# A change to a kernel

A Trainium2 kernel in Tile. Each change is traced through the code before it is run; then its result is given, and at the end why.

## The inputs

From the reference program:

~~~python
D_MODEL = 1024
BATCH = 1
SEQ = 2048
DEPTH = 1
MLA_HEADS = 4
MLA_NOPE = 128
MLA_ROPE = 64
MLA_V = 128
Q_LORA = D_MODEL // 4
KV_LORA = D_MODEL // 8
MLA_QK = MLA_NOPE + MLA_ROPE
MLA_WIDTH = MLA_HEADS * MLA_V
DIFF_HEADS = 4
DIFF_D = 64
DIFF_V = 2 * DIFF_D
DIFF_QK_WIDTH = DIFF_HEADS * 2 * DIFF_D
DIFF_WIDTH = DIFF_HEADS * DIFF_V
MIX_WIDTH = MLA_WIDTH + DIFF_WIDTH
IN_WIDTH = Q_LORA + KV_LORA + MLA_ROPE + 2 * DIFF_QK_WIDTH + DIFF_WIDTH
SPLITS = (Q_LORA, Q_LORA + KV_LORA, Q_LORA + KV_LORA + MLA_ROPE,
          Q_LORA + KV_LORA + MLA_ROPE + DIFF_QK_WIDTH,
          Q_LORA + KV_LORA + MLA_ROPE + 2 * DIFF_QK_WIDTH)
D_FF = 4 * D_MODEL
N_BUCKETS = 32
MAX_DISTANCE = 128
ROPE_THETA = 10000.0
EPS = 1e-6
Q_BLOCK = 128
kernel_name = "hybrid_mla_diffattn_encoder_layer"
_drawn_inputs = setup_inputs
def setup_inputs(seed: int = 0) -> dict:
    key = jax.random.key(seed)
    ks = jax.random.split(key, 24)
    f32 = jnp.float32
    def w(k, shape, fan_in):
        return jax.random.normal(k, shape, f32) * fan_in ** -0.5
    def gain(k, shape):
        return 1.0 + 0.02 * jax.random.normal(k, shape, f32)
    L = DEPTH
    return {
        "x": jax.random.normal(ks[0], (BATCH, SEQ, D_MODEL), f32),
        "attn_norm_w": gain(ks[1], (L, D_MODEL)),
        "w_in": w(ks[2], (L, D_MODEL, IN_WIDTH), D_MODEL),
        "q_a_norm_w": gain(ks[3], (L, Q_LORA)),
        "w_uq": w(ks[4], (L, Q_LORA, MLA_HEADS * MLA_QK), Q_LORA),
        "kv_a_norm_w": gain(ks[5], (L, KV_LORA)),
        "w_ukv": w(ks[6], (L, KV_LORA, MLA_HEADS * (MLA_NOPE + MLA_V)), KV_LORA),
        "mla_q_norm_w": gain(ks[7], (L, MLA_QK)),
        "mla_k_norm_w": gain(ks[8], (L, MLA_QK)),
        "diff_q_norm_w": gain(ks[9], (L, DIFF_D)),
        "diff_k_norm_w": gain(ks[10], (L, DIFF_D)),
        "lambda_q1": 0.1 * jax.random.normal(ks[11], (L, DIFF_D), f32),
        "lambda_k1": 0.1 * jax.random.normal(ks[12], (L, DIFF_D), f32),
        "lambda_q2": 0.1 * jax.random.normal(ks[13], (L, DIFF_D), f32),
        "lambda_k2": 0.1 * jax.random.normal(ks[14], (L, DIFF_D), f32),
        "diff_out_norm_w": gain(ks[15], (L, DIFF_V)),
        "w_out": w(ks[16], (L, MIX_WIDTH, D_MODEL), MIX_WIDTH),
        "mlp_norm_w": gain(ks[17], (L, D_MODEL)),
        "w_up": w(ks[18], (L, D_MODEL, D_FF), D_MODEL),
        "w_down": w(ks[19], (L, D_FF, D_MODEL), D_FF),
        "rel_bias": 0.5 * jax.random.normal(ks[20], (N_BUCKETS, DIFF_HEADS), f32),
    }
def setup_inputs(seed=0):
    import zlib
    import numpy as np
    out = dict(_drawn_inputs(seed))
    spreads = {}
    factors = {'q_a_norm_w': 8.0,
     'kv_a_norm_w': 8.0,
     'mla_q_norm_w': 8.0,
     'mla_k_norm_w': 8.0,
     'diff_q_norm_w': 4.787,
     'diff_k_norm_w': 4.698,
     'lambda_k2': 2.838,
     'diff_out_norm_w': 27.606,
     'mlp_norm_w': 9.249}
    for name, (base, spread) in spreads.items():
        noise = np.random.default_rng([zlib.crc32(name.encode()), seed]).standard_normal(out[name].shape)
        drawn = base * np.exp(spread * noise) if base else spread * noise
        out[name] = __import__('jax').numpy.asarray(drawn.astype(out[name].dtype))
    for name, factor in factors.items():
        out[name] = (out[name] * factor).astype(out[name].dtype)
    return out
~~~

## The kernel

This version passes the check below. Parts that the changes do not touch are left out, as marked.

~~~python
import math
import re
from contextlib import ExitStack
import numpy as np
import concourse.bass as bass
import concourse.tile as tile
from concourse import mybir
from concourse._compat import with_exitstack
F32 = mybir.dt.float32
F32R = mybir.dt.float32r
F16 = mybir.dt.float16
BF16 = mybir.dt.bfloat16
AF = mybir.ActivationFunctionType
ALU = mybir.AluOpType
AX = mybir.AxisListType.X
P = 128
S = 2048
D = 1024
NT = S // P
KD = D // P
CQ, CKV, RP = 256, 128, 64
GA = CQ + CKV + RP
IN_W = GA + 3 * 512
H = 4
FF = 4096
NFF = FF // P
EPS = 1e-6
LAM_INIT = 0.8 - 0.6 * math.exp(0.0)
SB, OB = 7, 1
QS = 2.0 ** 11
PS_ = 2.0 ** 12
VS = 2.0 ** 13
NPAIR = NFF // 2
GP = 2
PAIRS = {1: (0, 0), 2: (1, 1), 3: (6, 2), 4: (2, 6), 5: (3, 3), 6: (4, 4), 7: (5, 5)}
TOK = re.compile(r"([a-zA-Z]+?)(\d+)(['\"]?)(\d*)")
def _f(ap):
    return ap.bitcast(F32)
@with_exitstack
def encoder_layer(ctx: ExitStack, tc: tile.TileContext, a, out, stop=None):
    nc = tc.nc
    pool = ctx.enter_context(tc.tile_pool(name="sb", bufs=1))
    work = ctx.enter_context(tc.tile_pool(name="wk", bufs=1))
    psum = ctx.enter_context(tc.tile_pool(name="ps", bufs=1, space=bass.MemoryType.PSUM))
    drp = ctx.enter_context(tc.tile_pool(name="dr", bufs=1, space=bass.MemoryType.DRAM))
    const_pad = 48
    uid = [0]
    def nm(s):
        uid[0] += 1
        return f"{s}_{uid[0]}"
    BUFS = {"L": 7, "W": 22, "P": 8, "X4": 3, "N2": 6}
    def sb(tag, shape, dt=F32):
        return work.tile(shape, dt, tag=tag, name=nm(tag), bufs=BUFS[tag])
    def const(name, shape, dt=F32):
        return pool.tile(shape, dt, tag=name, name=name, bufs=1)
    def small(tag, shape, bufs=2, dt=F32):
        return pool.tile(shape, dt, tag=tag, name=nm(tag), bufs=bufs)
    turn = [0]
    def ps():
        turn[0] += 1
        return pso() if turn[0] % 8 == 0 else ps1()
    def ps1():
        return psum.tile([P, 512], F32, tag="D", name=nm("D"), bufs=SB)
    def pso():
        return psum.tile([P, 512], F32, tag="O", name=nm("O"), bufs=OB)
    def dram(name, shape, dt=F32):
        return drp.tile(shape, dt, tag=name, name=name)
    NOSYNC = mybir.DependencyInfo(mybir.DependencyClass.NoSync, mybir.DependencyReason.DATA)
    last = {}
    def ordered(ins):
        e = ins.ins.engine
        if e in last:
            tc.add_manual_dep(ins.ins, last[e].name, NOSYNC, reason="order")
        last[e] = ins.ins
    fence = {}
    def behind(*ins):
        for i in ins:
            f = fence.get(i.ins.engine)
            if f is not None:
                tc.add_manual_dep(i.ins, f.name, NOSYNC, reason="order")
    def set_fence(*ins):
        for i in ins:
            fence[i.ins.engine] = i.ins
    chain = [True]
    def dma(o, i):
        ins = nc.sync.dma_start(o, i)
        if chain[0]:
            ordered(ins)
    act = nc.scalar.activation
    mm = nc.tensor.matmul
    V = nc.vector
    G = nc.gpsimd
    def split(h, l, src, scale=None):
        hv = _f(h) if h.dtype == F32R else h
        if scale is None:
            return act(h, src, AF.Copy), V.tensor_tensor(l, src, hv, ALU.subtract)
        return act(h, src, AF.Copy, scale=scale), V.scalar_tensor_tensor(l, src, scale, hv, ALU.mult, ALU.subtract)
    def mm3(o, ah, al, bh, bl, first, last, more=False):
        return [
            mm(o, ah, bh, start=first, stop=False, skip_group_check=more),
            mm(o, ah, bl, start=False, stop=False, skip_group_check=more),
            mm(o, al, bh, start=False, stop=last, skip_group_check=more),
        ]
    def gscale(o, i, sc):
        return G.tensor_scalar(o, i, sc, 0.0, ALU.mult, ALU.add)
    root = []
    def rsqrt(o, d, tag, n):
        t = small(tag + "t", [P, n])
        u = small(tag + "u", [P, n])
        V.reciprocal(t, d)
        root.append(act(o, t, AF.Sqrt))
        V.tensor_tensor(u, o, o, ALU.mult)
        V.tensor_tensor(u, u, d, ALU.mult)
        V.tensor_scalar(u, u, -0.5, 1.5, ALU.mult, ALU.add)
        V.tensor_tensor(o, o, u, ALU.mult)
        return t
# ... lines 117 to 120 left out
    W_AT, W_QA, W_KV, W_ML, W_DO = 0, 8, 10, 11, 19
    def vec_setup():
        dma(wvec[:, W_QA : W_QA + 2], a["q_a_norm_w"].rearrange("o (k p) -> p (o k)", p=P))
        dma(wvec[:, W_KV : W_KV + 1], a["kv_a_norm_w"].rearrange("o (k p) -> p (o k)", p=P))
        dma(wvec[:, W_ML : W_ML + 8], a["mlp_norm_w"].rearrange("o (k p) -> p (o k)", p=P))
        dma(wvec[:, W_DO : W_DO + 1], a["diff_out_norm_w"].rearrange("o (k p) -> p (o k)", p=P))
# ... lines 127 to 135 left out
    NORMS = (("mla_q_norm_w", "mla_k_norm_w"), ("diff_q_norm_w", "diff_k_norm_w"))
    wr = []
    def attn_loads():
        wr.append(sb("N2", [P, 2, 256]))
        for j, (q, k) in enumerate(NORMS):
            n = (192, 64)[j]
            o = (0, 192)[j]
            dma(wr[0][:, 0, o : o + n], a[q].rearrange("o d -> (o d)").partition_broadcast(P))
            dma(wr[0][:, 1, o : o + n], a[k].rearrange("o d -> (o d)").partition_broadcast(P))
        dma(rb_b, a["rel_bias"].rearrange("b h -> (b h)").partition_broadcast(P))
# ... lines 146 to 189 left out
    hcD = [dram(f"hcD{i}", [P, 7, 2, 512], F16) for i in range(4)]
# ... lines 191 to 249 left out
    def load_wA():
        for q in range(4):
            raw = sb("P", [P, 2, GA])
            dma(raw, w_in[:, 2 * q : 2 * q + 2, 0:GA])
            wh = sb("W", [P, 2, GA], F32R)
            wl = sb("W", [P, 2, GA], F32R)
            for k in range(2):
                wA.append((wh[:, k, :], wl[:, k, :], raw[:, k, :]))
    def split_w(ws, w0):
        for k, (wh, wl, raw) in enumerate(ws):
            split(wh, wl, raw, wvec[:, w0 + k : w0 + k + 1])
    wU = []
    def load_wu():
        for src, n in ((a["w_uq"][0, 0:P, :], 768), (a["w_uq"][0, P : 2 * P, :], 768), (a["w_ukv"][0], D)):
            raw = sb("P", [P, n])
            dma(raw, src)
            wU.append((sb("W", [P, n], F32R), sb("W", [P, n], F32R), raw))
    wB, rawB = {}, {}
    def load_wB(g, q):
        raw = rawB[g, q] = sb("P" if 4 * g + q < 10 else "X4", [P, 2, 512])
        c0 = GA + 512 * g
        dma(raw, w_in[:, 2 * q : 2 * q + 2, c0 : c0 + 512])
# ... lines 272 to 274 left out
            w = sb("L", [P, 2, 2, 512], F32R)
# ... lines 276 to 295 left out
    def load_x(t):
        xt = sb("X4", [P, D])
        ins = nc.sync.dma_start(xt, x_ap[t])
        if chain[0]:
            ordered(ins)
        else:
            set_fence(ins)
        return xt
    def make_xT(xt):
        xh = sb("W", [P, KD, P], F32R)
        xl = sb("W", [P, KD, P], F32R)
        for hf in range(2):
            pt = ps()
            for k in range(4):
                c = 4 * hf + k
                nc.tensor.transpose(pt[:, k * P : (k + 1) * P], xt[:, c * P : (c + 1) * P], ident)
            v = pt.rearrange("p (k c) -> p k c", k=4)
            s = split(xh[:, 4 * hf : 4 * hf + 4, :], xl[:, 4 * hf : 4 * hf + 4, :], v)
            set_fence(*s)
        return xh, xl
    def junk(n):
        return sb("N2", [P, n], BF16)
# ... lines 318 to 320 left out
        act(junk(D), xt, AF.Square, accum_out=st[:, 0:1])
# ... lines 322 to 336 left out
        cT = sb("X4", [P, 2, 3, P], F32R)
# ... lines 338 to 357 left out
        zq = sb("W", [P, H, 192])
# ... lines 359 to 368 left out
        kr2 = sb("W", [P, 2, 512])
# ... lines 370 to 386 left out
        rs = small("rsA", [P, 12])
# ... lines 388 to 393 left out
        tq = tm[:, 0:H, :]
# ... lines 395 to 413 left out
    def weigh(v, c0, c1):
        w = wrow[:, c0:c1].unsqueeze(1).to_broadcast([P, v.shape[1], c1 - c0])
        G.tensor_tensor(v, v, w, ALU.mult)
    def flat(v):
        return v.rearrange("p a b c -> p (a b c)")
    def sweepA_keys(t, zq, kp, rot):
        tok = slice(t * P, (t + 1) * P)
        st = sb("N2", [P, H, 2, P], F16)
        split(st[:, :, 0], st[:, :, 1], kp, QS)
        dma(flat(kA[tok]), flat(st))
        st = sb("N2", [P, H, 2, RP], F16)
        split(st[:, :, 0], st[:, :, 1], rot, QS)
        dma(kR[tok].rearrange("t h c -> t (h c)"), flat(st))
    def sweepA_queries(t, zq, kp, rot):
        tok = slice(t * P, (t + 1) * P)
        weigh(zq, 0, 192)
        st = sb("N2", [P, H, 2, P], F16)
        split(st[:, :, 0], st[:, :, 1], zq[:, :, 0:P])
        dma(qA[tok, :, 0:2, :].rearrange("t h i c -> t h (i c)"), st.rearrange("p h i c -> p h (i c)"))
        st = sb("N2", [P, H, 2, 2, RP], F16)
        split(st[:, :, 0], st[:, :, 1], zq[:, :, P:192].unsqueeze(2).to_broadcast([P, H, 2, RP]))
        dma(qA[tok, :, 2:4, :].rearrange("t h i c -> t h (i c)"), st.rearrange("p h i g c -> p h (i g c)"))
# ... lines 436 to 456 left out
        rs = small("rsB", [P, 8])
# ... lines 458 to 477 left out
    TAIL = S - 3 * P
# ... lines 479 to 481 left out
    def keys(d, h):
        if d == 0:
            parts = [(("n", 0), kA[:, h, 0]), (("n", 1), kA[:, h, 1]), ("r", kR[:, h])]
        else:
            parts = [(("ab"[j % 2], j // 2), kB[:, h, j]) for j in range(4)]
        for n, src in parts:
            t = kv[d, h][n] = sb("W", [P, S], F16)
            yield t, src
    def turn_in(o, src):
        return nc.sync.dma_start_transpose(o, src)
    def load_band(h):
        b = kv[1, h]["band"] = sb("N2", [P, 384])
        dma(b, bandD[h][127 : 127 + 128 * 511].rearrange("(p j) -> p j", j=511)[:, 0:384])
    def load_cols(tiles, c0, c1):
        for t, src in tiles:
            turn_in(t[:, c0:c1].unsqueeze(1), src[c0:c1])
    def raw_v(d, h, q, tag):
        src = vD[d][:, h * P : (h + 1) * P].rearrange("(k p) d -> p k d", p=P)
        raw = sb(tag, [P, 8, P])
        behind(nc.sync.dma_start(raw, src[:, 8 * q : 8 * q + 8, :]))
        return raw
    def split_v(d, h, sl, raw):
        v = sb("W", [P, 8, 2, P], F16)
        split(v[:, :, 0, :], v[:, :, 1, :], raw, vsc[:, 4 * d + h : 4 * d + h + 1])
        sl.setdefault("v", []).append(v)
    def load_q(d, h, g):
        c = slice(512 * g, 512 * g + 512)
        q = sb("X4", [P, 4, 512], F16)
        behind(turn_in(q, (qA, qB)[d][c, h].rearrange("t j c -> t (j c)")))
        return q
    def tile_of(t):
        return (t - 1) % NT
# ... lines 514 to 524 left out
    def split_group(g):
        for q in range(4 if (g, 0) not in wB else 0):
            split_wB(g, q)
    def lower(t):
        if t < NT:
            fr[t] = sweepA_front(xs.pop(t), xT[t])
# ... lines 531 to 606 left out
        def __init__(self, passes, sg, lns, qt, band, sm):
            self.passes, self.sg, self.lns, self.qt, self.band, self.sm = passes, sg, lns, qt, band, sm
            self.nmx = small("nmx", [P, 8], 4)
            self.n = 0
            self.ch = []
            self.p = []
        def scores(self, c):
            s = ps1()
            kc = slice(512 * c, 512 * c + 512)
            for j, (st, mv) in enumerate(self.passes):
                ordered(mm(s, st, mv[:, kc], start=j == 0, stop=j == len(self.passes) - 1))
            self.ch.append(s)
# ... lines 619 to 632 left out
        def shift(self):
            self.nm = small("nm1", [P, 1], 4)
            ordered(V.tensor_reduce(self.nm, self.nmx[:, 0 : self.n], AX, ALU.max, negate=True))
            ordered(V.tensor_scalar(self.nm, self.nm, self.sg, self.lns, ALU.mult, ALU.add))
        def exp(self, c):
            if c % 2 == 0:
                self.p.append(sb("P", [P, 1024]))
            o = self.p[-1][:, 512 * (c % 2) : 512 * (c % 2) + 512]
            last_exp[:] = [act(o, self.ch[c], AF.Exp, bias=self.nm, scale=self.sg, accum_out=self.sm[:, c : c + 1])]
            ordered(last_exp[0])
    class Step:
        def __init__(self, h, qt, q, sl):
# ... lines 645 to 664 left out
            self.hl, self.pT, self.o = [None] * 2, [None] * 2, [None] * 2
        def sums(self, d):
            s1, r = self.s1[d], self.r[d]
            ordered(V.tensor_reduce(s1, self.sm[d], AX, ALU.add))
            ordered(V.reciprocal(r, s1))
            if d:
                self.cc = small("cc", [P, 1], 3)
                ordered(V.scalar_tensor_tensor(self.cc, s1[:, 0:1], neglam, r[:, 1:2], ALU.mult, ALU.mult))
        def rows(self, d):
            r = self.r[d]
            ordered(G.tensor_tensor(r[:, 0:1], r[:, 0:1], vin[:, H * d + self.h : H * d + self.h + 1], ALU.mult))
        def diff(self, hf):
            p1, p2 = self.soft[1].p[hf], self.soft[2].p[hf]
            ordered(V.scalar_tensor_tensor(p1, p2, self.cc, p1, ALU.mult, ALU.add))
        def hi(self, d, hf):
            if hf == 0:
                self.hl[d] = sb("L", [P, 2, S], F16)
            o = self.hl[d][:, 0, 1024 * hf : 1024 * hf + 1024]
            if d:
                ordered(act(o, self.soft[d].p[hf], AF.Copy))
            else:
                ordered(gscale(o, self.soft[d].p[hf], 1.0))
        def lo(self, d, hf):
            c = slice(1024 * hf, 1024 * hf + 1024)
            hl = self.hl[d]
            ordered(G.tensor_tensor(hl[:, 1, c], self.soft[d].p[hf], hl[:, 0, c], ALU.subtract))
        def transpose(self, d):
            self.pT[d] = sb("L", [P, 2 * NT, P], F16)
            set_fence(nc.sync.dma_start_transpose(self.pT[d], self.hl[d].rearrange("p i k -> p (i k)")))
        def pv(self, d, part, parts):
            if part == 0:
                self.o[d] = pso()
            od = self.o[d][:, 0:P]
            n = NT // parts
            for kb in range(part * n, part * n + n):
                v = self.sl[d]["v"][kb // 8][:, kb % 8]
                hT_, lT_ = self.pT[d][:, kb, :], self.pT[d][:, NT + kb, :]
                ordered(mm(od, hT_, v[:, 0], start=kb == 0, stop=False))
                ordered(mm(od, hT_, v[:, 1], start=False, stop=False))
                ordered(mm(od, lT_, v[:, 0], start=False, stop=kb == NT - 1))
        def store(self, d):
            ob = sb("N2", [P, P])
            ordered(act(ob, self.o[d][:, 0:P], AF.Copy, scale=self.r[d][:, 0:1]))
            dma(oD[self.qt][:, 4 * d + self.h, :], ob)
    PROG = """
# ... lines 710 to 741 left out
    OS = 2.0 ** 9
    def raw_wo(k):
        raw = sb("W", [P, D])
        behind(nc.sync.dma_start(raw, a["w_out"][0, k * P : (k + 1) * P, :]))
        return raw
    def spread(x):
        b = sb("N2", [P, P])
        V.tensor_copy(b, x.to_broadcast([P, P]))
        return b
    def across(o, b, floor=1e-30, pt=None):
        pt = ps1() if pt is None else pt
        ordered(mm(pt[:, 0:P], b, ident, start=True, stop=True))
        V.tensor_reduce(o, pt[:, 0:P], AX, ALU.max)
        V.tensor_scalar(o, o, floor, None, ALU.max)
    def wo_stat(k, raw):
        behind(V.tensor_reduce(wmx[:, k : k + 1], raw, AX, ALU.max, apply_absolute_value=True))
    wob = []
    def wo_front():
        behind(V.tensor_copy(fac[:, 0:H], vin[:, 0:H]))
        V.tensor_scalar(fac[:, H:KD], wf.to_broadcast([P, H]), 1.0 / OS, None, ALU.mult)
        V.tensor_tensor(womx, wmx, fac, ALU.mult)
        V.tensor_reduce(wot[:, 0:1], womx, AX, ALU.max, apply_absolute_value=True)
        wob.append(spread(wot[:, 0:1]))
    def wo_scale():
        across(wot[:, 0:1], wob.pop())
        V.reciprocal(wot[:, 1:2], wot[:, 0:1])
        V.tensor_scalar(wsc, fac, wot[:, 1:2], 2.0 ** 14, ALU.mult, ALU.mult)
        V.tensor_scalar(kin, wot[:, 0:1], 2.0 ** -14, None, ALU.mult)
    def split_wo(k, raw):
        w = sb("W", [P, 2, D], F16)
        behind(*split(w[:, 0], w[:, 1], raw, wsc[:, k : k + 1]))
        wo.append((w[:, 0], w[:, 1]))
    raww = []
    def wo_step(qt):
        raw = raww.pop() if raww else None
        if qt != KD:
            raww.append(raw_wo(qt if qt < KD else qt - KD - 1))
        if 0 < qt <= KD:
            wo_stat(qt - 1, raw)
        if qt == KD:
            wo_front()
        elif qt == KD + 1:
            wo_scale()
        elif qt > KD + 1:
            split_wo(qt - KD - 2, raw)
    def loads(h):
        ks = [x for d in (1, 0) for x in keys(d, h)]
        for qt in range(NT):
            if qt % 2 and ks:
                t, src = ks.pop(0)
                behind(turn_in(t.unsqueeze(1), src))
            if qt in VQ:
                i = VQ.index(qt)
                split_v(i // 2, h, kv[i // 2, h], raw_v(i // 2, h, i % 2, "P"))
            if qt == NT - 1:
                load_band(h)
            yield
    hT = {}
    w_up = a["w_up"].rearrange("o (k p) f -> p (o k) f", p=P)
    acc = {}
    def ml_setup():
        w = wvec[:, W_ML : W_ML + KD]
        V.tensor_reduce(mlx[:, 1:2], w, AX, ALU.max, apply_absolute_value=True)
        across(mlx[:, 0:1], spread(mlx[:, 1:2]))
        V.reciprocal(mlx[:, 1:2], mlx[:, 0:1])
        V.tensor_scalar(w, w, mlx[:, 1:2], 2.0 ** 8, ALU.mult, ALU.mult)
    def out_load(t):
        ot = sb("X4", [P, 2 * H, P])
        dma(ot, oD[t])
        st = small("stO", [P, 4])
        jk = sb("N2", [P, 512], BF16)
        for h in range(H):
            i = act(jk[:, P * h : P * h + P], ot[:, H + h, :], AF.Square, accum_out=st[:, h : h + 1])
            if t != ORDER[0]:
                behind(i)
        return ot, st
    def out_scale(ot, st):
        V.tensor_scalar(st, st, 1.0 / P, EPS, ALU.mult, ALU.add)
        rs = small("rsO", [P, 4])
        rsqrt(rs, st, "nO", 4)
        behind(root[-1])
        V.tensor_scalar(rs, rs, OS, None, ALU.mult)
        for h in range(H):
            gscale(ot[:, H + h, :], ot[:, H + h, :], rs[:, h : h + 1])
        return ot
    def out_front(ot, first=False):
        mix = sb("W", [P, 2, KD, P], F16)
        mh, ml = mix[:, 0], mix[:, 1]
        for hf in range(2):
            pt = ps()
            for k in range(4):
                ordered(nc.tensor.transpose(pt[:, k * P : (k + 1) * P], ot[:, 4 * hf + k, :], ident))
            h, l = mh[:, 4 * hf : 4 * hf + 4], ml[:, 4 * hf : 4 * hf + 4]
            v = pt.rearrange("p (k c) -> p k c", k=4)
            if first and hf == 0:
                V.tensor_copy(h, v)
                V.tensor_tensor(l, v, h, ALU.subtract)
            else:
                split(h, l, v)
            yield mh, ml
    def out_mid(t, j, mh, ml, hfs=(0, 1)):
        if j == 0 and hfs[0] == 0:
            acc[t] = sb("P", [P, D])
            behind(nc.sync.dma_start(acc[t], x_ap[t]))
        if hfs[0] == 0:
            sums[j] = ps()
        po = sums[j]
        c = slice(512 * j, 512 * j + 512)
        for k in range(4 * hfs[0], 4 * hfs[-1] + 4):
            for i in mm3(po, mh[:, k, :], ml[:, k, :], wo[k][0][:, c], wo[k][1][:, c], k == 0, k == KD - 1):
                ordered(i)
        if hfs[-1]:
            V.scalar_tensor_tensor(acc[t][:, c], po, kin, acc[t][:, c], ALU.mult, ALU.add)
    sums = {}
    ys = {}
    def out_norm(t):
        x2 = acc.pop(t)
        dma(x2D[t], x2)
        act(sb("N2", [P, D], BF16), x2, AF.Square, accum_out=ssq[:, t : t + 1])
        v = small("msX", [P, 1])
        V.tensor_scalar(v, ssq[:, t : t + 1], 1.0 / D, EPS, ALU.mult, ALU.add)
        rs = small("rsX", [P, 1])
        rsqrt(rs, v, "nX", 1)
        y = ys[t] = sb("P", [P, D])
        V.tensor_scalar(y, x2, rs, None, ALU.mult)
    stage = {}
    def combine_rows(b1, b2, put):
        b11, b21, b12, b22 = b1[:, 0], b1[:, 1], b2[:, 0], b2[:, 1]
        s = sb("P", [P, 2, 512])
        t1, t2 = s[:, 0], s[:, 1]
        G.tensor_tensor(t1, b12, b11, ALU.subtract)
        put(0, b11)
        G.tensor_tensor(t2, b22, t1, ALU.subtract)
        put(1, b21)
        G.tensor_tensor(b12, b22, b12, ALU.subtract)
        put(2, b22)
        put(3, t1)
        G.tensor_tensor(b21, b21, t2, ALU.subtract)
        put(4, t2)
        put(5, b12)
        put(6, b21)
    def out_back(t):
        y = ys.pop(t)
        if t == 0:
            for i in range(7):
                b = sb("L", [P, 2, 4, 512], F16)
                hT[0, i] = b[:, 0], b[:, 1]
        st = stage[t] = sb("P", [P, 2, 512])
        for hf in range(2):
            pt = ps()
            for k in range(4):
                c = 4 * hf + k
                ordered(nc.tensor.transpose(pt[:, k * P : (k + 1) * P], y[:, c * P : (c + 1) * P], ident))
            for k in range(4):
                c = W_ML + 4 * hf + k
                act(st[:, hf, k * P : k * P + P], pt[:, k * P : k * P + P], AF.Copy, scale=wvec[:, c : c + 1])
        if t < 8:
            return
        tq = t % 4
        def put(i, x):
            if t < 12:
                split(hT[0, i][0][:, tq], hT[0, i][1][:, tq], x)
            else:
                o = sb("N2", [P, 2, 512], F16)
                split(o[:, 0], o[:, 1], x)
                dma(hcD[tq][:, i].rearrange("p l c -> p (l c)"), o.rearrange("p l c -> p (l c)"))
        combine_rows(stage.pop(t - 8), stage.pop(t), put)
    ORDER = [t for i in range(8) for t in (i, i + 8)]
    def out_proj():
        order = ORDER
        ot = {0: out_scale(*loaded)}
        last_wo = raww + [raw_wo(KD - 1)]
        front = out_front(ot.pop(0), True)
        mix = next(front)
        for j in range(2):
            out_mid(order[0], j, *mix, (0,))
        for k, raw in enumerate(last_wo):
            split_wo(KD - 2 + k, raw)
        yield
        next(front)
        ot[1] = out_scale(*out_load(order[1]))
        for i, t in enumerate(order):
            if i + 2 < NT:
                ot[i + 2] = out_scale(*out_load(order[i + 2]))
            hfs = (0, 1)[i == 0 :]
            out_mid(t, 0, *mix, hfs)
            nxt = list(out_front(ot.pop(i + 1))) if i + 1 < NT else [None]
            out_mid(t, 1, *mix, hfs)
            mix = nxt[-1]
            if i == 1:
                ml_setup()
            if i >= 1:
                out_back(order[i - 1])
            out_norm(t)
            if i == 3:
                down_load(0, "W")
            if i == 4:
                down_max(0)
                rawd.clear()
            for p, j in enumerate((7, 9, 13)):
                if i == j:
                    up_load(p, "W" if p < 2 else "X4")
                if i == j + 1:
                    up_stat(p)
                if i == j + 2 and p < 2:
                    up_scale(p)
                    up_weights(p)
            yield
        out_back(order[-1])
    SLOT = (0, 1, 5, 2, 3, 4, 6)
    raws, sqs, wup = {}, {}, {}
    rawd, dmx, dsc = {}, {}, {}
    def up_load(p, tag):
        raws[p] = [sb(tag, [P, 2, 512]) for _ in range(2)]
        for i, r in enumerate(raws[p]):
            f = 2 * p + i
            dma(r.rearrange("p h (k f) -> p (h k) f", f=P), w_up[:, :, f * P : (f + 1) * P])
    def up_stat(p):
        q = sqs[p] = sb("N2", [P, 2 * P], BF16)
        for i, r in enumerate(raws[p]):
            sq = sb("N2", [P, KD, P], BF16)
            act(sq, r.rearrange("p h (k f) -> p (h k) f", f=P), AF.Square)
            with nc.allow_low_precision("a bound"):
                V.tensor_reduce(q[:, i * P : i * P + P], sq.rearrange("p k f -> p f k"), AX, ALU.add)
    def up_scale(p, pt=None):
        pt = ps() if pt is None else pt
        ordered(mm(pt[:, 0 : 2 * P], onesb, sqs[p], start=True, stop=True))
        t = small("usc", [P, 4])
        V.tensor_reduce(t[:, 0:1], pt[:, 0 : 2 * P], AX, ALU.max)
        V.tensor_scalar(t[:, 0:1], t[:, 0:1], 1.02, 1e-12, ALU.mult, ALU.max)
        V.reciprocal(t[:, 1:2], t[:, 0:1])
        c = cwt[:, p : p + 1]
        act(c, t[:, 1:2], AF.Sqrt, scale=2.0 ** 26)
        V.reciprocal(t[:, 2:3], c)
        V.tensor_tensor(gpt[:, p : p + 1], t[:, 2:3], t[:, 2:3], ALU.mult)
    def up_weights(p):
        ra, rb_ = raws.pop(p)
        w = wup[p] = [sb("W", [P, 2, 2, 512], F16) for _ in range(4)]
        c = cwt[:, p : p + 1]
        w1b, w2b, w1a, w2a = rb_[:, 0], rb_[:, 1], ra[:, 0], ra[:, 1]
        s = sb("N2", [P, 512])
        G.tensor_tensor(s, w1b, w2b, ALU.add)
        split(w[0][:, :, 0], w[0][:, :, 1], ra, c)
        G.tensor_tensor(w1b, w1a, w1b, ALU.subtract)
        split(w[1][:, 0, 0], w[1][:, 0, 1], s, c)
        G.tensor_tensor(s, s, w1a, ALU.subtract)
        split(w[2][:, :, 0], w[2][:, :, 1], rb_, c)
        G.tensor_tensor(w2a, w2a, s, ALU.subtract)
        split(w[1][:, 1, 0], w[1][:, 1, 1], s, c)
        split(w[3][:, 0, 0], w[3][:, 0, 1], w2a, c)
    def down_load(g, tag):
        n = 2 if tag == "L" else 1
        ts = [sb(tag, [P, n, 2, 512]) for _ in range(2 * GP // n)]
        rawd[g] = [ts[i // n][:, i % n] for i in range(2 * GP)]
        for i, r in enumerate(rawd[g]):
            f = 2 * GP * g + i
            dma(r.rearrange("p h c -> p (h c)"), a["w_down"][0, f * P : (f + 1) * P, :])
    def down_max(g):
        m = dmx[g] = small("dmx", [P, 2 * GP])
        for i, r in enumerate(rawd[g]):
            V.tensor_reduce(m[:, i : i + 1], r.rearrange("p h c -> p (h c)"), AX, ALU.max, apply_absolute_value=True)
    qnext = []
    VQ = (2, 6, 10, 15)
    prev = prev2 = None
    for h in range(H):
        ahead = loads(h + 1) if h + 1 < H else iter(())
        for qt in range(NT):
            n = NT * h + qt
            if qt % 4 == 0 and n:
                qs = qnext.pop(), load_q(1, h, qt // 4)
            fetch = [lambda: next(ahead, None), lambda: None]
            if qt % 4 == 2 and n + 2 < NT * H:
                fetch[1] = lambda: qnext.append(load_q(0, *divmod(n // 4 + 1, 4)))
            if h == H - 1:
                fetch[0] = lambda: wo_step(qt)
            if h == H - 1 and qt == NT - 1:
                loaded = out_load(ORDER[0])
            cur = Step(h, qt, list(qs), [kv[d, h] for d in range(2)])
            run(PROG, (cur, prev, prev2), fetch)
            prev2, prev = prev, cur
            if h == 0 and qt == 0:
                v_scales()
                for i in range(4):
# ... lines 1025 to 1028 left out
    rest = out_proj()
    next(rest)
    for _ in range(2):
        run(PROG, (None, prev, prev2))
        prev2, prev = prev, None
        next(rest)
    for _ in rest:
        pass
    out_ap = out.rearrange("b (t p) d -> (b t) p d", p=P)
    def block(bank, lefts, rights, first):
        n = len(lefts)
        for k, ((ah, al), (bh, bl)) in enumerate(zip(lefts, rights)):
            for i in mm3(bank, ah, al, bh, bl, first and k == 0, k == n - 1, not first):
                ordered(i)
    US = 2.0 ** -19
    bank = [ps() for _ in range(8)]
    def up_step(n, c, p, hook):
        X, Y, Z = bank[3 * (n % 2) : 3 * (n % 2) + 3]
        w = wup[p]
        def prod(bank, n, first):
            ia, ib = PAIRS[n]
            s, i = divmod(SLOT[ia], 2)
            bh, bl = hT[c, ib]
            block(
                bank,
                [(w[s][:, i, 0, k * P : k * P + P], w[s][:, i, 1, k * P : k * P + P]) for k in range(4)],
                [(bh[:, :, k * P : k * P + P], bl[:, :, k * P : k * P + P]) for k in range(4)],
                first,
            )
        ca, cb = sb("X4", [P, 2, 512]), sb("P", [P, 2, 512])
        u11, u21, u12, u22 = ca[:, 0], ca[:, 1], cb[:, 0], cb[:, 1]
        def square(x):
            act(x, x, AF.Relu)
            act(x, x, AF.Square)
        prod(X, 1, True)
        act(u11, X, AF.Copy, scale=US)
        prod(Z, 5, True)
        act(u22, Z, AF.Copy, scale=US)
        prod(X, 6, False)
        act(u12, X, AF.Copy, scale=US)
        prod(Y, 2, True)
        V.scalar_tensor_tensor(u11, Y, US, u11, ALU.mult, ALU.add)
        square(u11)
        prod(X, 7, False)
        V.scalar_tensor_tensor(u22, X, US, u22, ALU.mult, ALU.add)
        square(u22)
        hook()
        prod(Z, 3, False)
        V.scalar_tensor_tensor(u12, Z, US, u12, ALU.mult, ALU.add)
        V.scalar_tensor_tensor(u12, u12, 0.0, u12, ALU.max, ALU.mult)
        prod(X, 4, False)
        act(u21, X, AF.Relu, scale=US)
        act(u21, u21, AF.Square)
        s = sb("P", [P, 2, 512])
        dst = uD[p // GP][4 * c : 4 * c + 4, :, p % GP].rearrange("t p i l c -> p t (i l c)")
        def put(i, x, n=2):
            o = sb("P" if n == 2 else "N2", [P, 4, n, 2, P], F16)
            h, l = (o[:, :, :, j].rearrange("p t i c -> p i t c") for j in range(2))
            v = x.rearrange("p i (t c) -> p i t c", t=4)
            act(h, v, AF.Copy)
            V.tensor_tensor(l, v, h, ALU.subtract)
            dma(dst[:, :, 2 * P * i : 2 * P * (i + n)], o.rearrange("p t i l c -> p t (i l c)"))
        G.tensor_tensor(s[:, 0], u12, u22, ALU.add)
        G.tensor_tensor(u12, u11, u12, ALU.subtract)
        G.tensor_tensor(s[:, 1], s[:, 0], u11, ALU.subtract)
        put(4, cb)
        put(2, s)
        put(0, ca)
        G.tensor_tensor(u21, u21, s[:, 1], ALU.subtract)
        put(6, ca[:, 1:2], 1)
    def down_front(g):
        m = dmx[g]
        for q in range(GP):
            V.tensor_scalar(m[:, 2 * q : 2 * q + 2], m[:, 2 * q : 2 * q + 2], gpt[:, GP * g + q : GP * g + q + 1], None, ALU.mult)
        t = small("dmt", [P, 1])
        V.tensor_reduce(t, m, AX, ALU.max)
        dsc[g] = spread(t)
    def down_scale(g):
        o = small("dsc", [P, GP + 3])
        across(o[:, GP : GP + 1], dsc[g], pt=bank[6 if g == 0 else 0])
        V.reciprocal(o[:, GP + 1 : GP + 2], o[:, GP : GP + 1])
        V.tensor_scalar(o[:, 0:GP], gpt[:, GP * g : GP * g + GP], o[:, GP + 1 : GP + 2], 2.0 ** 13, ALU.mult, ALU.mult)
        V.tensor_scalar(o[:, GP + 1 : GP + 2], o[:, GP : GP + 1], mlx[:, 0:1], 2.0 ** 9, ALU.mult, ALU.mult)
        V.tensor_scalar(o[:, GP + 2 : GP + 3], o[:, GP + 1 : GP + 2], mlx[:, 0:1], None, ALU.mult)
        dsc[g] = o
    wdn = {}
    def down_weights(g):
        t = [sb("L", [P, 2, GP, 2, 512], F16) for _ in range(3)] + [sb("W", [P, 1, GP, 2, 512], F16)]
        w = wdn[g] = [t[s // 2][:, s % 2] for s in SLOT]
        r = rawd.pop(g)
        for q in range(GP):
            ra, rb_ = r[2 * q : 2 * q + 2]
            c = dsc[g][:, q : q + 1]
            b11, b12, b21, b22 = ra[:, 0], ra[:, 1], rb_[:, 0], rb_[:, 1]
            s = sb("X4", [P, 2, 512])
            t1, t2 = s[:, 0], s[:, 1]
            def put(i, x):
                split(w[i][:, q, 0], w[i][:, q, 1], x, c)
            G.tensor_tensor(t1, b12, b11, ALU.subtract)
            put(0, b11)
            G.tensor_tensor(t2, b22, t1, ALU.subtract)
            put(3, t1)
            G.tensor_tensor(b12, b22, b12, ALU.subtract)
            put(4, t2)
            put(1, b21)
            G.tensor_tensor(b21, b21, t2, ALU.subtract)
            put(5, b12)
            put(2, b22)
            put(6, b21)
    us = {}
    def down_u(g, taus, tag="P"):
        for t in taus:
            if tag == "L":
                u = sb("L", [P, GP, 7, 2, P], F16)
                us[t] = [u[:, q] for q in range(GP)]
            else:
                us[t] = [sb(tag, [P, 7, 2, P], F16) for _ in range(GP)]
            for q, u in enumerate(us[t]):
                dma(u.rearrange("p i l c -> p (i l c)"), uD[g][t, :, q].rearrange("p i l c -> p (i l c)"))
    accs = {}
    def down_accs(taus):
        for t in taus:
            accs[t] = []
            for tt in (t, t + 8):
                x = sb("W", [P, D])
                dma(x, x2D[tt])
                accs[t] += [x[:, 0:512], x[:, 512:D]]
    TURN = ({"X": 0, "Z": 2, "Y": 4}, {"X": 6, "Z": 4, "Y": 2})
    def down_steps(g, n, taus, hook):
        part = {}
        bk = {(t, b): bank[TURN[n % 2][b] + i] for i, t in enumerate(taus) for b in "XYZ"}
        w, lam = wdn[g], dsc[g][:, GP + 2 : GP + 3]
        def prod(t, name, n, first):
            ia, ib = PAIRS[n]
            u, s = us[t], SLOT[ia]
            block(
                bk[t, name],
                [(u[q][:, s, 0], u[q][:, s, 1]) for q in range(GP)],
                [(w[ib][:, q, 0], w[ib][:, q, 1]) for q in range(GP)],
                first,
            )
        def keep(t, name, to):
            part[t, to] = x = sb("N2", [P, 512])
            act(x, bk[t, name], AF.Copy, scale=lam)
        def add(t, name, to):
            x = accs[t][to]
            V.scalar_tensor_tensor(x, bk[t, name], lam, x, ALU.mult, ALU.add)
            if (t, to) in part:
                G.tensor_tensor(x, x, part.pop((t, to)), ALU.add)
        for name, n, first, then, to in (
            ("X", 1, True, keep, 0),
            ("Z", 5, True, keep, 3),
            ("X", 6, False, keep, 1),
            ("Y", 2, True, add, 0),
            ("X", 7, False, add, 3),
            ("Z", 3, False, add, 1),
            ("X", 4, False, add, 2),
        ):
            if n == 4:
                hook()
            for t in taus:
                prod(t, name, n, first)
                then(t, name, to)
    steps = [(p, c) for c in range(2) for p in range(4)]
    steps += [(p, c) for p in range(4, NPAIR - 2) for c in range(2)]
    steps += [(p, c) for c in range(2) for p in range(NPAIR - 2, NPAIR)]
    fresh = [p if i < 8 or (p, 0) == (p, c) else None for i, (p, c) in enumerate(steps)] + [None] * 3
    for i in range(7):
        b = [sb("W", [P, 4, 512], F16) for _ in range(2)]
        hT[1, i] = b
        for l in range(2):
            for tq in range(4):
                dma(b[l][:, tq], hcD[tq][:, i, l])
    scaled = {0, 1}
    last_step = len(steps) - 1
    for n, (p, c) in enumerate(steps):
        nxt, nxt2, nxt3 = fresh[n + 1 : n + 4]
        if n and nxt is not None:
            up_weights(nxt)
        if nxt3 is not None:
            up_load(nxt3, "P")
        if n == 2:
            down_front(0)
        if n == last_step - 1:
            down_load(0, "L")
        if n == last_step:
            down_weights(0)
            down_u(0, (0, 1), "L")
        def hook():
            if nxt2 is not None and nxt2 not in scaled:
                up_scale(nxt2, bank[6 + n % 2])
                scaled.add(nxt2)
            if n == 3:
                down_scale(0)
        up_step(n, c, p, hook)
        if nxt3 is not None and nxt3 not in sqs:
            up_stat(nxt3)
        if (p, 0) not in steps[n + 1 :] and (p, 1) not in steps[n + 1 :] or n < 8:
            wup.pop(p)
    hT.clear()
    NG = NPAIR // GP
    TS = [(0, 1), (2, 3), (4, 5), (6, 7)]
    for g in range(NG):
        for i, taus in enumerate(TS):
            if g == 0:
                down_accs(taus)
            if i < 3 or g + 1 < NG:
                down_u(*((g, TS[i + 1]) if i < 3 else (g + 1, TS[0])))
            if g + 1 < NG:
                if i == 0:
                    down_load(g + 1, "W")
                if i == 2:
                    down_weights(g + 1)
            def hook():
                if i == 1 and g + 1 < NG:
                    down_scale(g + 1)
            down_steps(g, i, taus, hook)
            if i == 0 and g + 1 < NG:
                down_max(g + 1)
                down_front(g + 1)
            if g == NG - 1:
                for t in taus:
                    for j, x in enumerate(accs[t]):
                        dma(out_ap[t + 8 * (j // 2)][:, 512 * (j % 2) : 512 * (j % 2) + 512], x)
        wdn.pop(g)
_INS = [
    "x", "attn_norm_w", "w_in", "q_a_norm_w", "w_uq", "kv_a_norm_w", "w_ukv", "mla_q_norm_w", "mla_k_norm_w",
# ... lines 1256 to 1258 left out
def _shape_constants():
# ... lines 1260 to 1278 left out
    for r in range(32):
        kb, part = r % 16, r // 16
        far[kb, r] = 1.0
        for qb in range(NT):
            if kb < qb - 1:
                m[r, part, qb] = 1.0
            elif kb > qb + 1:
                m[r, 2 + part, qb] = 1.0
    c["c_farmask"] = m
    c["c_far"] = far
    return c
def kernel(**inputs):
# ... lines 1291 to 1298 left out
    for name, v in given.items():
        arrays[f"in_{name}_dram"] = v
        args[name] = nc.dram_tensor(f"in_{name}_dram", v.shape, _mybir.dt.from_np(v.dtype), kind="ExternalInput").ap()
    out = nc.dram_tensor("out_0_dram", (1, S, D), F32, kind="ExternalOutput").ap()
# ... lines 1303 to 1307 left out
~~~

## The check

Each version is built for the chip and then run in the instruction-level simulator with its race detector on. The run must end, and the outputs must be finite and agree with the reference within bounds. A version can fail by a data race, a semaphore race, a deadlock, NaN or inf, wrong values, a read of memory that it has not written, or a refusal by the build. The simulator fills memory that was never written with NaN and refuses most reads of bytes that still belong to an earlier tile. Tile gives a tile its slot at its first write; tiles of one tag take their slots in the order in which the code first writes them, while other ready work may be reordered; a deadlock over slots is found when the kernel is built.

## Change 1, to the kernel above

~~~diff
--- before.py
+++ after.py
@@ -865,20 +865,38 @@
         y = ys[t] = sb("P", [P, D])
         V.tensor_scalar(y, x2, rs, None, ALU.mult)
     stage = {}
+    behind_products, last_step = [], 4 * NPAIR // 2 - 1
+    def tick(n):
+        for _ in range(n):
+            while behind_products:
+                try:
+                    next(behind_products[0])
+                    break
+                except StopIteration:
+                    behind_products.pop(0)
+    def drain(upto=None):
+        while behind_products and (upto is None or upto in behind_products):
+            tick(1)
     def combine_rows(b1, b2, put):
         b11, b21, b12, b22 = b1[:, 0], b1[:, 1], b2[:, 0], b2[:, 1]
         s = sb("P", [P, 2, 512])
         t1, t2 = s[:, 0], s[:, 1]
         G.tensor_tensor(t1, b12, b11, ALU.subtract)
         put(0, b11)
+        yield
         G.tensor_tensor(t2, b22, t1, ALU.subtract)
         put(1, b21)
+        yield
         G.tensor_tensor(b12, b22, b12, ALU.subtract)
         put(2, b22)
+        yield
+        G.tensor_tensor(b21, b21, t2, ALU.subtract)
         put(3, t1)
-        G.tensor_tensor(b21, b21, t2, ALU.subtract)
+        yield
         put(4, t2)
+        yield
         put(5, b12)
+        yield
         put(6, b21)
     def out_back(t):
         y = ys.pop(t)
@@ -905,7 +923,7 @@
                 o = sb("N2", [P, 2, 512], F16)
                 split(o[:, 0], o[:, 1], x)
                 dma(hcD[tq][:, i].rearrange("p l c -> p (l c)"), o.rearrange("p l c -> p (l c)"))
-        combine_rows(stage.pop(t - 8), stage.pop(t), put)
+        behind_products.append(combine_rows(stage.pop(t - 8), stage.pop(t), put))
     ORDER = [t for i in range(8) for t in (i, i + 8)]
     def out_proj():
         order = ORDER
@@ -925,29 +943,31 @@
                 ot[i + 2] = out_scale(*out_load(order[i + 2]))
             hfs = (0, 1)[i == 0 :]
             out_mid(t, 0, *mix, hfs)
+            tick(2)
             nxt = list(out_front(ot.pop(i + 1))) if i + 1 < NT else [None]
+            if i >= 2:
+                out_back(order[i - 2])
+            tick(1)
             out_mid(t, 1, *mix, hfs)
             mix = nxt[-1]
             if i == 1:
                 ml_setup()
-            if i >= 1:
-                out_back(order[i - 1])
             out_norm(t)
+            tick(2)
             if i == 3:
                 down_load(0, "W")
             if i == 4:
-                down_max(0)
-                rawd.clear()
-            for p, j in enumerate((7, 9, 13)):
+                behind_products.append(down_max(0))
+            for p, j in enumerate((4, 7, 13)):
                 if i == j:
                     up_load(p, "W" if p < 2 else "X4")
                 if i == j + 1:
-                    up_stat(p)
-                if i == j + 2 and p < 2:
+                    behind_products.append(up_stat(p))
+                if i == j + 3 and p < 2:
                     up_scale(p)
-                    up_weights(p)
+                    behind_products.append(up_weights(p))
             yield
-        out_back(order[-1])
+        out_back(order[-2])
     SLOT = (0, 1, 5, 2, 3, 4, 6)
     raws, sqs, wup = {}, {}, {}
     rawd, dmx, dsc = {}, {}, {}
@@ -961,6 +981,7 @@
         for i, r in enumerate(raws[p]):
             sq = sb("N2", [P, KD, P], BF16)
             act(sq, r.rearrange("p h (k f) -> p (h k) f", f=P), AF.Square)
+            yield
             with nc.allow_low_precision("a bound"):
                 V.tensor_reduce(q[:, i * P : i * P + P], sq.rearrange("p k f -> p f k"), AX, ALU.add)
     def up_scale(p, pt=None):
@@ -982,12 +1003,16 @@
         s = sb("N2", [P, 512])
         G.tensor_tensor(s, w1b, w2b, ALU.add)
         split(w[0][:, :, 0], w[0][:, :, 1], ra, c)
+        yield
         G.tensor_tensor(w1b, w1a, w1b, ALU.subtract)
         split(w[1][:, 0, 0], w[1][:, 0, 1], s, c)
+        yield
         G.tensor_tensor(s, s, w1a, ALU.subtract)
         split(w[2][:, :, 0], w[2][:, :, 1], rb_, c)
+        yield
         G.tensor_tensor(w2a, w2a, s, ALU.subtract)
         split(w[1][:, 1, 0], w[1][:, 1, 1], s, c)
+        yield
         split(w[3][:, 0, 0], w[3][:, 0, 1], w2a, c)
     def down_load(g, tag):
         n = 2 if tag == "L" else 1
@@ -1000,6 +1025,9 @@
         m = dmx[g] = small("dmx", [P, 2 * GP])
         for i, r in enumerate(rawd[g]):
             V.tensor_reduce(m[:, i : i + 1], r.rearrange("p h c -> p (h c)"), AX, ALU.max, apply_absolute_value=True)
+            yield
+        if g == 0:
+            rawd.pop(g)
     qnext = []
     VQ = (2, 6, 10, 15)
     prev = prev2 = None
@@ -1041,8 +1069,9 @@
             for i in mm3(bank, ah, al, bh, bl, first and k == 0, k == n - 1, not first):
                 ordered(i)
     US = 2.0 ** -19
+    drain()
     bank = [ps() for _ in range(8)]
-    def up_step(n, c, p, hook):
+    def up_step(n, c, p, hook, per):
         X, Y, Z = bank[3 * (n % 2) : 3 * (n % 2) + 3]
         w = wup[p]
         def prod(bank, n, first):
@@ -1062,23 +1091,33 @@
             act(x, x, AF.Square)
         prod(X, 1, True)
         act(u11, X, AF.Copy, scale=US)
+        tick(per)
         prod(Z, 5, True)
         act(u22, Z, AF.Copy, scale=US)
+        tick(per)
         prod(X, 6, False)
         act(u12, X, AF.Copy, scale=US)
+        tick(per)
         prod(Y, 2, True)
         V.scalar_tensor_tensor(u11, Y, US, u11, ALU.mult, ALU.add)
         square(u11)
+        tick(per)
         prod(X, 7, False)
         V.scalar_tensor_tensor(u22, X, US, u22, ALU.mult, ALU.add)
         square(u22)
+        tick(per)
         hook()
         prod(Z, 3, False)
         V.scalar_tensor_tensor(u12, Z, US, u12, ALU.mult, ALU.add)
         V.scalar_tensor_tensor(u12, u12, 0.0, u12, ALU.max, ALU.mult)
+        tick(per)
         prod(X, 4, False)
         act(u21, X, AF.Relu, scale=US)
         act(u21, u21, AF.Square)
+        tick(per)
+        behind_products.insert(len(behind_products) if n == last_step else 0, up_rest(c, p, ca, cb))
+    def up_rest(c, p, ca, cb):
+        u11, u21, u12, u22 = ca[:, 0], ca[:, 1], cb[:, 0], cb[:, 1]
         s = sb("P", [P, 2, 512])
         dst = uD[p // GP][4 * c : 4 * c + 4, :, p % GP].rearrange("t p i l c -> p t (i l c)")
         def put(i, x, n=2):
@@ -1091,10 +1130,14 @@
         G.tensor_tensor(s[:, 0], u12, u22, ALU.add)
         G.tensor_tensor(u12, u11, u12, ALU.subtract)
         G.tensor_tensor(s[:, 1], s[:, 0], u11, ALU.subtract)
+        yield
         put(4, cb)
+        yield
         put(2, s)
+        yield
         put(0, ca)
         G.tensor_tensor(u21, u21, s[:, 1], ALU.subtract)
+        yield
         put(6, ca[:, 1:2], 1)
     def down_front(g):
         m = dmx[g]
@@ -1116,25 +1159,25 @@
         t = [sb("L", [P, 2, GP, 2, 512], F16) for _ in range(3)] + [sb("W", [P, 1, GP, 2, 512], F16)]
         w = wdn[g] = [t[s // 2][:, s % 2] for s in SLOT]
         r = rawd.pop(g)
-        for q in range(GP):
-            ra, rb_ = r[2 * q : 2 * q + 2]
+        sums = [sb("X4", [P, 2, 512]) for _ in range(GP)]
+        def put(q, i, x):
             c = dsc[g][:, q : q + 1]
-            b11, b12, b21, b22 = ra[:, 0], ra[:, 1], rb_[:, 0], rb_[:, 1]
-            s = sb("X4", [P, 2, 512])
-            t1, t2 = s[:, 0], s[:, 1]
-            def put(i, x):
-                split(w[i][:, q, 0], w[i][:, q, 1], x, c)
-            G.tensor_tensor(t1, b12, b11, ALU.subtract)
-            put(0, b11)
-            G.tensor_tensor(t2, b22, t1, ALU.subtract)
-            put(3, t1)
-            G.tensor_tensor(b12, b22, b12, ALU.subtract)
-            put(4, t2)
-            put(1, b21)
-            G.tensor_tensor(b21, b21, t2, ALU.subtract)
-            put(5, b12)
-            put(2, b22)
-            put(6, b21)
+            split(w[i][:, q, 0], w[i][:, q, 1], x, c)
+        for j in range(7):
+            for q in range(GP):
+                ra, rb_ = r[2 * q : 2 * q + 2]
+                b11, b12, b21, b22 = ra[:, 0], ra[:, 1], rb_[:, 0], rb_[:, 1]
+                t1, t2 = sums[q][:, 0], sums[q][:, 1]
+                if j == 0:
+                    G.tensor_tensor(t1, b12, b11, ALU.subtract)
+                elif j == 1:
+                    G.tensor_tensor(t2, b22, t1, ALU.subtract)
+                elif j == 2:
+                    G.tensor_tensor(b12, b22, b12, ALU.subtract)
+                elif j == 4:
+                    G.tensor_tensor(b21, b21, t2, ALU.subtract)
+                put(q, *((0, b11), (3, t1), (4, t2), (1, b21), (5, b12), (2, b22), (6, b21))[j])
+                yield
     us = {}
     def down_u(g, taus, tag="P"):
         for t in taus:
@@ -1189,6 +1232,7 @@
             for t in taus:
                 prod(t, name, n, first)
                 then(t, name, to)
+                tick(1)
     steps = [(p, c) for c in range(2) for p in range(4)]
     steps += [(p, c) for p in range(4, NPAIR - 2) for c in range(2)]
     steps += [(p, c) for c in range(2) for p in range(NPAIR - 2, NPAIR)]
@@ -1199,36 +1243,47 @@
         for l in range(2):
             for tq in range(4):
                 dma(b[l][:, tq], hcD[tq][:, i, l])
-    scaled = {0, 1}
+    scaled, made = {0, 1}, {}
     last_step = len(steps) - 1
     for n, (p, c) in enumerate(steps):
         nxt, nxt2, nxt3 = fresh[n + 1 : n + 4]
+        if n in made:
+            drain(made[n])
         if n and nxt is not None:
-            up_weights(nxt)
+            made[n + 1] = up_weights(nxt)
+            behind_products.append(made[n + 1])
         if nxt3 is not None:
             up_load(nxt3, "P")
+            if nxt3 not in sqs:
+                made[nxt3, "stat"] = up_stat(nxt3)
+                behind_products.append(made[nxt3, "stat"])
         if n == 2:
             down_front(0)
         if n == last_step - 1:
             down_load(0, "L")
         if n == last_step:
-            down_weights(0)
+            made["down"] = down_weights(0)
+            behind_products.append(made["down"])
             down_u(0, (0, 1), "L")
         def hook():
+            if n == 0:
+                out_back(ORDER[-1])
+                tick(1)
             if nxt2 is not None and nxt2 not in scaled:
+                if (nxt2, "stat") in made:
+                    drain(made[nxt2, "stat"])
                 up_scale(nxt2, bank[6 + n % 2])
                 scaled.add(nxt2)
             if n == 3:
                 down_scale(0)
-        up_step(n, c, p, hook)
-        if nxt3 is not None and nxt3 not in sqs:
-            up_stat(nxt3)
+        up_step(n, c, p, hook, 4 if n in (0, last_step) else 2)
         if (p, 0) not in steps[n + 1 :] and (p, 1) not in steps[n + 1 :] or n < 8:
             wup.pop(p)
     hT.clear()
     NG = NPAIR // GP
     TS = [(0, 1), (2, 3), (4, 5), (6, 7)]
     for g in range(NG):
+        drain(made["down"])
         for i, taus in enumerate(TS):
             if g == 0:
                 down_accs(taus)
@@ -1238,14 +1293,16 @@
                 if i == 0:
                     down_load(g + 1, "W")
                 if i == 2:
-                    down_weights(g + 1)
+                    made["down"] = down_weights(g + 1)
+                    behind_products.append(made["down"])
             def hook():
                 if i == 1 and g + 1 < NG:
+                    drain()
+                    down_front(g + 1)
                     down_scale(g + 1)
             down_steps(g, i, taus, hook)
             if i == 0 and g + 1 < NG:
-                down_max(g + 1)
-                down_front(g + 1)
+                behind_products.append(down_max(g + 1))
             if g == NG - 1:
                 for t in taus:
                     for j, x in enumerate(accs[t]):
~~~

### Trace

**Step 1, the hunks in order.**
- `tick`, `drain` and `behind_products` are new: a Python queue of generators that sets where instructions are emitted.
- `combine_rows` becomes a generator (tag P for `s`). The `G` update of `b21` moves ahead of `put(3, t1)`.
- `out_back` appends that generator instead of running it. Its `put` writes `hT[0, i]` or DRAM `hcD[tq]`.
- `out_proj`: `out_back` lags by two tiles and sits between the two `out_mid` calls. It ends with `out_back(order[-2])`. Loads for up pairs 0 and 1 move to i = 4 and 7. `rawd.clear()` becomes a pop inside `down_max`.
- `up_stat`, `up_weights`, `down_max` and `down_weights` become generators. `down_weights` takes two X4 sums and interleaves q.
- `drain()` comes before `bank`. `up_step` gets `tick(per)`, and its tail becomes `up_rest`.
- Step loop: `made` holds generators to drain. The hook of n = 0 runs `out_back(ORDER[-1])`.
- Down loop: `drain(made["down"])`, ticks in `down_steps`, and `down_front` moves to the hook at i == 1.

**Step 2, the reorder in `combine_rows`.** Does moving `G.tensor_tensor(b21, b21, t2, ALU.subtract)` above `put(3, t1)` alter a value? `put(3)` reads t1 only, and t2 was formed in the second piece. `put(1, b21)` was emitted before the update, and b21 is not read again until `put(6)`. The values are unchanged.

**Step 3, tick counts in `out_proj`.** A `combine_rows` has six yields. Its seventh piece ends in StopIteration inside a tick, which then goes on to the next generator, so it costs six ticks. Each trip gives 2 + 1 + 2 = 5 ticks, and one combine arrives every two trips, so ten ticks face six. `down_max` adds 4, each `up_stat` 2 and each `up_weights` 4, which fits in the spare. `up_scale(0)` comes at i = 7, with `up_stat(0)` appended at i = 5; two trips of ticks stand between them. `drain()` before `bank` empties whatever is left. No backlog grows.

**Step 4, which tiles `out_back` gets.** `ORDER` is 0, 8, 1, 9, ..., 7, 15.
- At i = 2, `out_back(order[0])` is tile 0, which makes the seven L tiles for `hT[0, i]`.
- At i = 3 it is tile 8, which combines with `stage[0]`.
- At i = 15 it is `order[13]` = 14, so `hcD[2]` is queued.
- After the loop, `order[-2]` = 7. Since `t < 8` it only fills `stage[7]` and returns.

Tile 15 remains. Its `tq = t % 4` is 3, and 15 is not below 12, so its `put` is the only printed writer of `hcD[3]`: `dma(hcD[tq][:, i]...)` for i = 0..6. Tiles 12, 13 and 14 write `hcD[0]`, `hcD[1]` and `hcD[2]`.

**Step 5, where `hcD[3]` is read.** Is tile 15's combine emitted before the loads of `hT[1, i]`? The order after `out_proj` is:
- `for _ in rest: pass`
- `drain()`, which covers combines up to tile 14 but not 15, whose generator does not yet exist
- `bank = [...]`
- the build of `steps` and `fresh`
- the unchanged loop `for i in range(7): ... dma(b[l][:, tq], hcD[tq][:, i, l])`
- only then `for n, (p, c) in enumerate(steps)`, whose n = 0 calls `up_step`
- inside it, after `prod(X, 7, False)`, `hook()` runs `out_back(ORDER[-1])`

By hand: trip i = 0, l = 0, tq = 0..2 reads DRAM tiles that tiles 12 to 14 wrote. At tq = 3 it reads `hcD[3][:, 0, 0]`, for which no write has been emitted. The middle trip i = 3 and the last, i = 6, l = 1, tq = 3, are the same: 14 reads of `hcD[3]`.

**Step 6, can anything order the late write ahead of the read?** Dependencies follow the order in which accesses are traced. A write traced after a read becomes a write-after-read: the store of tile 15 waits for the load. The sync queue also issues the load first. No `made` entry covers these loads, and `hT[1, i]` is not refilled later: it is assigned once and cleared after the step loop. The 14 loads therefore take bytes of a DRAM tile that nothing has written. `hcD` is one tile per index with its own tag, so no earlier version of it supplies data.

**Step 7, the consequence.** `hT[1, ib]` feeds `prod` for c == 1, first at n = 4. The token columns from `tq` = 3 would be NaN there, or the read is refused when it is made. Either way the unwritten read comes before any product made from it.

**Step 8, PSUM slots in the hook.** `out_back` in the hook calls `ps()` twice with `bank[0]` to `bank[2]` live. Could these wait for ever? The eight `bank` tiles take turns T+1 to T+8, so the new ones repeat the tags of `bank[0]` and `bank[1]`. If both are D, D slots are free, because `bank[3]` onwards is not yet written, and both are released after their ACT reads. If one were O (one slot, held by a bank used throughout), the ordered PE chain would stall. Printed calls in `out_proj` are 30 + 32 + 32 + 2 = 96, which is 0 modulo 8. T then depends on left-out callers such as `sweepA_front`, so this cannot be settled here.

**Step 9, X4 and P around n = 1.** X4 has 3 slots: two raws of pair 2 and `ca` of step 0. `ca` of step 1 is written before `up_rest(0)` is emitted. Is that a cycle? `up_rest(0)` needs s, o and DMA, none of which needs the new `ca`, and other ready work may pass the waiting ACT write. In P order come s, the first o, then `cb`, whose `prod(Z, 5)` precedes the PE wait on `ca`. The nine ticks at and after the hook of n = 0 finish tile 15's combine, so its P tiles can leave. No cycle appears.

**Step 10, remaining places.** `down_weights` keeps each formula and its order within a q: t1, t2, b12, `put` of b21, then the b21 update. `down_front(g + 1)` follows `drain()`, so all the maxima in `dmx` are written. `drain(made["down"])` at the top of each g precedes the products using `wdn[g]`. `made[n]` is drained before the step that takes those weights. Engines and operand memories are unchanged from the printed operations.

**Step 11, weighing.** The certain fault is the set of 14 loads of `hcD[3]` that precede its only writer on every schedule. The PSUM turn is only possible and rests on unseen lines. NaN in later products would follow from the same read. The forecast is a failure by a read of memory never written, met at the loads of `hT[1, i]`.

Verdict before the run: it reads memory that it has not written, or goes out of bounds (chance of passing: 4 in 100).

### Result

The version deadlocked.

~~~text
DeadlockException: Deadlock detected!
Tile L_4439_26690 (needed by I-26692, InstDMACopy from kernel.py::86) is waiting for a slot of tag 'L' of pool 'wk' (bufs=7); all of that tag's slots are held by L_3681_20400, L_3682_20401, L_3683_20402, L_3684_20403, L_3685_20404, L_3686_20405, L_3687_20406.
Tile P_4084_22782 (needed by I-22783, InstActivation from kernel.py::1127) is waiting for a slot of tag 'P' of pool 'wk' (bufs=8); all of that tag's slots are held by P_4043_22432, P_4044_22433, P_4062_22602, P_4063_22603, P_4065_22607, P_4077_22753, P_4078_22754, P_4083_22778.
If the tiles on a line above must be live at the same time, raise bufs= for their tag or give some of them another tag.
  line 1360, in kernel: with _tile.TileContext(nc, schedule_with_timeline_sim=True) as tc:
~~~

## Trying a fix

The P line names `P_4084`, the first `o` of `up_rest` for step 1, written during n = 2. Its eight holders, counted from `nm`, are the raws of pair 3 (4043, 4044), of pair 0 (4062, 4063) and of pair 1 (4077, 4078), `cb` of step 1 (4065) and `s` (4083). Pair 3 leaves only through `up_weights(3)`. That generator was appended behind `up_rest(1)`, so its N2 tile `s` follows the N2 tile of `put(6, ...)`, which needs the later P tiles: a cycle. The L line is the later `down_load(0, "L")`, held up behind it by `hT[0, i]`. Formerly `up_weights` came first. It must lead the queue again; every step through n = 5 holds three pairs likewise. Trace step 5's late write of `hcD[3]` is a separate fault, so those loads move behind step 0.

~~~diff
--- before.py
+++ after.py
@@ -1238,10 +1238,11 @@
     steps += [(p, c) for c in range(2) for p in range(NPAIR - 2, NPAIR)]
     fresh = [p if i < 8 or (p, 0) == (p, c) else None for i, (p, c) in enumerate(steps)] + [None] * 3
-    for i in range(7):
-        b = [sb("W", [P, 4, 512], F16) for _ in range(2)]
-        hT[1, i] = b
-        for l in range(2):
-            for tq in range(4):
-                dma(b[l][:, tq], hcD[tq][:, i, l])
+    def load_second_half():
+        for i in range(7):
+            b = [sb("W", [P, 4, 512], F16) for _ in range(2)]
+            hT[1, i] = b
+            for l in range(2):
+                for tq in range(4):
+                    dma(b[l][:, tq], hcD[tq][:, i, l])
     scaled, made = {0, 1}, {}
     last_step = len(steps) - 1
@@ -1252,5 +1253,5 @@
         if n and nxt is not None:
             made[n + 1] = up_weights(nxt)
-            behind_products.append(made[n + 1])
+            behind_products.insert(0, made[n + 1])
         if nxt3 is not None:
             up_load(nxt3, "P")
@@ -1278,4 +1279,6 @@
                 down_scale(0)
         up_step(n, c, p, hook, 4 if n in (0, last_step) else 2)
+        if n == 0:
+            load_second_half()
         if (p, 0) not in steps[n + 1 :] and (p, 1) not in steps[n + 1 :] or n < 8:
             wup.pop(p)
~~~

At n = 2 the P tag now holds three raw pairs and two `cb` tiles, exactly eight; `up_weights(3)` needs no P tile and frees two before `s` and `o`. Its five pieces and the five of `up_rest` fit in fourteen ticks. Tile 15's combine is wholly emitted by the nine ticks of step 0, so the moved loads follow its stores and precede their first use at n = 4. The exact fit of P, and W at 22, are the risk. Chance of passing: 77 in 100.

The patched version passed the check.

The build now orders every instruction and the check passes; the patched version was not run on a chip. The patch cures both faults while keeping the queue. It gives up placing the tail of the previous step ahead of `up_weights`, and it starts the `hT[1, i]` loads after step 0. The words "Formerly `up_weights` came first" hold only against the load and the products of the same trip: before the change the tail of the previous step was emitted earlier still, inside `up_step`, but no third raw pair had been loaded by then. The queue insertion and the moved loads ran together, so neither is proven alone.

## Why change 1 failed

The deciding rule is the check's: tiles of one tag get their slots at first write, in code order. A queue that sets where instructions are emitted therefore also sets slot order, for N2 as well as for P. In the kernel before the change, `up_weights(nxt)` stood before `up_load(nxt3, "P")`, and each tail ran in its own step.

The second fault has another rule: of the writes to its bytes, a read waits only for those traced before it. Before the change, `out_back(order[-1])` stored tile 15 inside `out_proj`, ahead of the loads of `hcD[3]`. The moved loads are again traced after that store.

On a chip. The build stops while the instructions are being ordered, so no program exists and nothing reaches a chip.

The trace in hindsight. Step 9 failed. It asked about P at n = 1 and closed with "No cycle appears". It never counted n = 2, where a third raw pair is loaded while the oldest is still unconsumed, and it did not follow the dependence of `put(6)` on `put(0, ca)`. `BUFS`, `fresh` and the queue order were printed.

Steps 4 to 6 found a separate fault, and the code supports them. Its outcome was not run, because the build stopped first. Step 11 wrongly forecast that read as the failure that would be met: a deadlock over slots is found when the kernel is built. The PSUM wait that step 8 left open is not in the message, and the patched version, which keeps those `ps()` calls, passed.

To carry over. When consumers of loaded tiles are deferred into a queue while their loads stay in place, count the tag's live tiles at each trip until the pattern is steady, not only the first, and check that, when all of that tag's slots are held, at least one instruction which frees one of them does not come behind the one that needs a new slot, in its own tag or through another tag's order.
